# Compressed-branch prompt scores: one full-height matmul per query group against a block-diagonal key operand, with its storage, fill, handshake and softmax views

A Trainium2 kernel in raw Bass, reviewed for correctness before it was run.

## The reference

~~~python
import math, functools
import jax, jax.numpy as jnp
from jax import lax
import numpy as np
D_MODEL = 1024
BATCH = 1
SEQ = 512
DEPTH = 1
DEC_BATCH = 8
DEC_SEQ = 8
PAST_LEN = 256
PAGE_SIZE = 128
N_HEADS = 8
N_KV = 2
GROUP = N_HEADS // N_KV
HEAD_DIM = 64
ATTN_W = N_HEADS * HEAD_DIM
KV_W = N_KV * HEAD_DIM
CMP_LEN = 32
CMP_STRIDE = 16
SEL_LEN = 64
N_SEL = 8
WINDOW = 512
Q_BLOCK = 128
FORCE_BONUS = 1000.0
CONV_CH = D_MODEL // 2
CONV_WIDTH = 31
D_FF = 2816
FFN_CONV_WIDTH = 3
IN_W = ATTN_W + 6 * KV_W + 3 * N_HEADS + 2 * CONV_CH + 2 * D_MODEL
EPS = 1e-6
NEG = -1e30
TINY = 1e-30
kernel_name = "nsa_conformer_gated_hybrid_step"
def rmsnorm(x, g):
    x32 = x.astype(jnp.float32)
    y = x32 * lax.rsqrt(jnp.mean(x32 * x32, -1, keepdims=True) + EPS) * g.astype(jnp.float32)
    return y.astype(x.dtype)
def layernorm(x, g, b):
    x32 = x.astype(jnp.float32)
    mu = jnp.mean(x32, -1, keepdims=True)
    xc = x32 - mu
    var = jnp.mean(xc * xc, -1, keepdims=True)
    return (xc * lax.rsqrt(var + EPS) * g.astype(jnp.float32) + b.astype(jnp.float32)).astype(x.dtype)
def masked_softmax(s, mask):
    s = jnp.where(mask, s.astype(jnp.float32), NEG)
    m = jnp.max(s, -1, keepdims=True)
    e = jnp.where(mask, jnp.exp(s - m), 0.0)
    return e / jnp.maximum(jnp.sum(e, -1, keepdims=True), TINY)
def causal_dwconv(u_ext, w, b):
    C = u_ext.shape[-1]
    y = lax.conv_general_dilated(u_ext, w[:, None, :], (1,), 'VALID',
                                 dimension_numbers=('NWC', 'WIO', 'NWC'), feature_group_count=C)
    return y + b
def compress_blocks(k, w, b):
    B, T, G, HD = k.shape
    n_cmp = (T - CMP_LEN) // CMP_STRIDE + 1
    idx = (jnp.arange(n_cmp) * CMP_STRIDE)[:, None] + jnp.arange(CMP_LEN)[None, :]
    blk = jnp.transpose(k[:, idx], (0, 1, 3, 2, 4)).reshape(B, n_cmp, G, CMP_LEN * HD)
    return blk @ w + b
def sel_blocks(k):
    B, T, G, HD = k.shape
    n_slc = -(-T // SEL_LEN)
    k = jnp.pad(k, ((0, 0), (0, n_slc * SEL_LEN - T), (0, 0), (0, 0)))
    return jnp.transpose(k.reshape(B, n_slc, SEL_LEN, G, HD), (0, 3, 1, 2, 4))
def cmp_to_sel_map(n_cmp, n_slc):
    s = jnp.arange(n_cmp) * CMP_STRIDE
    e = s + CMP_LEN - 1
    js = jnp.arange(n_slc) * SEL_LEN
    je = js + SEL_LEN - 1
    return ((s[:, None] <= je[None, :]) & (e[:, None] >= js[None, :])).astype(jnp.float32)
def nsa_core(q, t, gates, kcmp, vcmp, cmp_end, sel_map, ks_blk, vs_blk, kw, vw, kw_pos):
    B, Tq = q.shape[:2]
    q = q * (HEAD_DIM ** -0.5)
    s_c = jnp.einsum('bqgrd,bngd->bqgrn', q, kcmp)
    p_c = masked_softmax(s_c, (cmp_end[None, :] <= t[:, None])[None, :, None, None, :])
    o_c = jnp.einsum('bqgrn,bngd->bqgrd', p_c.astype(vcmp.dtype), vcmp)
    imp = jnp.einsum('bqgrn,nj->bqgj', p_c, sel_map)
    n_slc = sel_map.shape[1]
    jb = jnp.arange(n_slc)
    cur = (t // SEL_LEN)[:, None]
    valid = (jb[None, :] * SEL_LEN) <= t[:, None]
    forced = (jb[None, :] == 0) | (jb[None, :] == cur) | (jb[None, :] == cur - 1)
    score = jnp.where(valid[None, :, None, :],
                      imp + FORCE_BONUS * forced[None, :, None, :].astype(jnp.float32), -1.0)
    n_top = min(N_SEL, n_slc)
    _, sel = lax.top_k(score, n_top)
    bi = jnp.arange(B)[:, None, None, None]
    gi = jnp.arange(N_KV)[None, None, :, None]
    k_s = ks_blk[bi, gi, sel]
    v_s = vs_blk[bi, gi, sel]
    kpos = sel[..., None] * SEL_LEN + jnp.arange(SEL_LEN)
    mask_s = (kpos <= t[None, :, None, None, None]).reshape(B, Tq, N_KV, 1, n_top * SEL_LEN)
    s_s = jnp.einsum('bqgrd,bqgnkd->bqgrnk', q, k_s).reshape(B, Tq, N_KV, GROUP, n_top * SEL_LEN)
    p_s = masked_softmax(s_s, mask_s).reshape(B, Tq, N_KV, GROUP, n_top, SEL_LEN)
    o_s = jnp.einsum('bqgrnk,bqgnkd->bqgrd', p_s.astype(v_s.dtype), v_s)
    dt = t[:, None] - kw_pos[None, :]
    mask_w = ((dt >= 0) & (dt <= WINDOW) & (kw_pos >= 0)[None, :])[None, :, None, None, :]
    s_w = jnp.einsum('bqgrd,bkgd->bqgrk', q, kw)
    p_w = masked_softmax(s_w, mask_w)
    o_w = jnp.einsum('bqgrk,bkgd->bqgrd', p_w.astype(vw.dtype), vw)
    return (gates[:, :, 0][..., None] * o_c + gates[:, :, 1][..., None] * o_s
            + gates[:, :, 2][..., None] * o_w)
def nsa_prompt(q, gates, kc, vc, ks, vs, kw, vw, phi):
    w_pk, b_pk, w_pv, b_pv = phi
    B, S = q.shape[:2]
    kcmp = compress_blocks(kc, w_pk, b_pk)
    vcmp = compress_blocks(vc, w_pv, b_pv)
    n_cmp = kcmp.shape[1]
    cmp_end = jnp.arange(n_cmp) * CMP_STRIDE + (CMP_LEN - 1)
    ks_blk = sel_blocks(ks)
    vs_blk = sel_blocks(vs)
    sel_map = cmp_to_sel_map(n_cmp, ks_blk.shape[2])
    kw_pad = jnp.pad(kw, ((0, 0), (WINDOW, 0), (0, 0), (0, 0)))
    vw_pad = jnp.pad(vw, ((0, 0), (WINDOW, 0), (0, 0), (0, 0)))
    nb = S // Q_BLOCK
    qb = q.reshape(B, nb, Q_BLOCK, N_KV, GROUP, HEAD_DIM).swapaxes(0, 1)
    gb = gates.reshape(B, nb, Q_BLOCK, 3, N_KV, GROUP).swapaxes(0, 1)
    def one_block(args):
        q_i, g_i, i = args
        start = i * Q_BLOCK
        t = start + jnp.arange(Q_BLOCK)
        kw_i = lax.dynamic_slice_in_dim(kw_pad, start, WINDOW + Q_BLOCK, axis=1)
        vw_i = lax.dynamic_slice_in_dim(vw_pad, start, WINDOW + Q_BLOCK, axis=1)
        kw_pos = start - WINDOW + jnp.arange(WINDOW + Q_BLOCK)
        return nsa_core(q_i, t, g_i, kcmp, vcmp, cmp_end, sel_map, ks_blk, vs_blk, kw_i, vw_i, kw_pos)
    o = lax.map(one_block, (qb, gb, jnp.arange(nb)))
    o = o.swapaxes(0, 1).reshape(B, S, ATTN_W)
    win = jnp.stack([kw, vw], 2)[:, -WINDOW:]
    return o, win
def nsa_sample(q, gates, kc, vc, ks, vs, kw, vw, phi, past, win_buf):
    w_pk, b_pk, w_pv, b_pv = phi
    P = past.shape[1]
    WB = win_buf.shape[1]
    Tq = q.shape[1]
    kc_all = jnp.concatenate([past[:, :, 0], kc], 1)
    vc_all = jnp.concatenate([past[:, :, 1], vc], 1)
    ks_all = jnp.concatenate([past[:, :, 2], ks], 1)
    vs_all = jnp.concatenate([past[:, :, 3], vs], 1)
    kcmp = compress_blocks(kc_all, w_pk, b_pk)
    vcmp = compress_blocks(vc_all, w_pv, b_pv)
    n_cmp = kcmp.shape[1]
    cmp_end = jnp.arange(n_cmp) * CMP_STRIDE + (CMP_LEN - 1)
    ks_blk = sel_blocks(ks_all)
    vs_blk = sel_blocks(vs_all)
    sel_map = cmp_to_sel_map(n_cmp, ks_blk.shape[2])
    new_w = jnp.stack([kw, vw], 2)
    win_all = jnp.concatenate([win_buf, new_w], 1)
    kw_pos = P - WB + jnp.arange(WB + Tq)
    t = P + jnp.arange(Tq)
    o = nsa_core(q, t, gates, kcmp, vcmp, cmp_end, sel_map, ks_blk, vs_blk,
                 win_all[:, :, 0], win_all[:, :, 1], kw_pos)
    return o.reshape(q.shape[0], Tq, ATTN_W), win_all[:, -WINDOW:]
def mixer_inputs(z, w_in):
    B, T = z.shape[:2]
    sizes = [ATTN_W] + [KV_W] * 6 + [3 * N_HEADS, 2 * CONV_CH]
    cuts = [int(c) for c in np.cumsum(sizes)]
    pieces = jnp.split(z @ w_in, cuts, axis=-1)
    q = pieces[0].reshape(B, T, N_KV, GROUP, HEAD_DIM)
    kc, vc, ks, vs, kw, vw = [p.reshape(B, T, N_KV, HEAD_DIM) for p in pieces[1:7]]
    g_nsa = jax.nn.sigmoid(pieces[7]).reshape(B, T, 3, N_KV, GROUP)
    u2 = pieces[8]
    u = u2[..., :CONV_CH] * jax.nn.sigmoid(u2[..., CONV_CH:])
    g_mrg = jax.nn.sigmoid(pieces[9]).reshape(B, T, 2, D_MODEL)
    return q, kc, vc, ks, vs, kw, vw, g_nsa, u, g_mrg
def conformer_conv(u, hist, conv_w, conv_b, ln_g, ln_b):
    ext = jnp.concatenate([hist, u], 1)
    y = jax.nn.silu(layernorm(causal_dwconv(ext, conv_w, conv_b), ln_g, ln_b))
    return y, ext[:, -(CONV_WIDTH - 1):]
def conv_ffn(z, hist, w_up, cw, cb, w_down):
    ext = jnp.concatenate([hist, z @ w_up], 1)
    h = causal_dwconv(ext, cw, cb)
    g, v = jnp.split(h, 2, axis=-1)
    return (jax.nn.gelu(g, approximate=True) * v) @ w_down, ext[:, -(FFN_CONV_WIDTH - 1):]
def trunk_layer(x, attend, conv_hist, ffn_hist, g_mix_pre, g_mix_post, g_ffn_pre, g_ffn_post, w_in,
                w_attn_out, conv_w, conv_b, conv_ln_g, conv_ln_b, w_conv_out, w_out, w_up,
                ffn_conv_w, ffn_conv_b, w_down):
    z = rmsnorm(x, g_mix_pre)
    q, kc, vc, ks, vs, kw, vw, g_nsa, u, g_mrg = mixer_inputs(z, w_in)
    o_attn, win_state = attend(q, g_nsa, kc, vc, ks, vs, kw, vw)
    o_conv, conv_state = conformer_conv(u, conv_hist, conv_w, conv_b, conv_ln_g, conv_ln_b)
    h = (g_mrg[:, :, 0] * (o_attn @ w_attn_out) + g_mrg[:, :, 1] * (o_conv @ w_conv_out)) @ w_out
    x = x + rmsnorm(h, g_mix_post)
    f, ffn_state = conv_ffn(rmsnorm(x, g_ffn_pre), ffn_hist, w_up, ffn_conv_w, ffn_conv_b, w_down)
    x = x + rmsnorm(f, g_ffn_post)
    kv_rows = jnp.stack([kc, vc, ks, vs], 2)
    return x, kv_rows, win_state, conv_state, ffn_state
def setup_inputs(seed: int = 0) -> dict:
    key = jax.random.key(seed)
    ks = list(jax.random.split(key, 32))
    f32 = jnp.float32
    def nrm(k, shape, scale):
        return jax.random.normal(k, shape, f32) * scale
    n_pages = PAST_LEN // PAGE_SIZE
    n_used = DEC_BATCH * n_pages
    n_phys = n_used + max(1, n_used // 4)
    win_buf = min(WINDOW, PAST_LEN)
    page_table = jax.random.permutation(ks[0], n_phys)[:n_used].reshape(DEC_BATCH, n_pages).astype(jnp.int32)
    return {
        "x_prompt": nrm(ks[1], (BATCH, SEQ, D_MODEL), 1.0),
        "x_sample": nrm(ks[2], (DEC_BATCH, DEC_SEQ, D_MODEL), 1.0),
        "cache_kv": nrm(ks[3], (DEPTH, n_phys, PAGE_SIZE, 4, N_KV, HEAD_DIM), 1.0),
        "state_kv_win": nrm(ks[4], (DEPTH, DEC_BATCH, win_buf, 2, N_KV, HEAD_DIM), 1.0),
        "state_conv": nrm(ks[5], (DEPTH, DEC_BATCH, CONV_WIDTH - 1, CONV_CH), 0.5),
        "state_ffn": nrm(ks[6], (DEPTH, DEC_BATCH, FFN_CONV_WIDTH - 1, 2 * D_FF), 1.0),
        "page_table": page_table,
        "norm_mix_pre": 1.0 + nrm(ks[7], (DEPTH, D_MODEL), 0.05),
        "norm_mix_post": 1.0 + nrm(ks[8], (DEPTH, D_MODEL), 0.05),
        "norm_ffn_pre": 1.0 + nrm(ks[9], (DEPTH, D_MODEL), 0.05),
        "norm_ffn_post": 1.0 + nrm(ks[10], (DEPTH, D_MODEL), 0.05),
        "w_in": nrm(ks[11], (DEPTH, D_MODEL, IN_W), D_MODEL ** -0.5),
        "w_phi_k": nrm(ks[12], (DEPTH, CMP_LEN * HEAD_DIM, HEAD_DIM), (CMP_LEN * HEAD_DIM) ** -0.5),
        "b_phi_k": nrm(ks[13], (DEPTH, HEAD_DIM), 0.02),
        "w_phi_v": nrm(ks[14], (DEPTH, CMP_LEN * HEAD_DIM, HEAD_DIM), (CMP_LEN * HEAD_DIM) ** -0.5),
        "b_phi_v": nrm(ks[15], (DEPTH, HEAD_DIM), 0.02),
        "w_attn_out": nrm(ks[16], (DEPTH, ATTN_W, D_MODEL), ATTN_W ** -0.5),
        "conv_w": nrm(ks[17], (DEPTH, CONV_WIDTH, CONV_CH), CONV_WIDTH ** -0.5),
        "conv_b": nrm(ks[18], (DEPTH, CONV_CH), 0.02),
        "conv_ln_g": 1.0 + nrm(ks[19], (DEPTH, CONV_CH), 0.05),
        "conv_ln_b": nrm(ks[20], (DEPTH, CONV_CH), 0.02),
        "w_conv_out": nrm(ks[21], (DEPTH, CONV_CH, D_MODEL), CONV_CH ** -0.5),
        "w_out": nrm(ks[22], (DEPTH, D_MODEL, D_MODEL), D_MODEL ** -0.5),
        "w_up": nrm(ks[23], (DEPTH, D_MODEL, 2 * D_FF), D_MODEL ** -0.5),
        "ffn_conv_w": nrm(ks[24], (DEPTH, FFN_CONV_WIDTH, 2 * D_FF), FFN_CONV_WIDTH ** -0.5),
        "ffn_conv_b": nrm(ks[25], (DEPTH, 2 * D_FF), 0.02),
        "w_down": nrm(ks[26], (DEPTH, D_FF, D_MODEL), D_FF ** -0.5),
    }
def reference(x_prompt, x_sample, cache_kv, state_kv_win, state_conv, state_ffn, page_table,
              norm_mix_pre, norm_mix_post, norm_ffn_pre, norm_ffn_post, w_in,
              w_phi_k, b_phi_k, w_phi_v, b_phi_v, w_attn_out, conv_w, conv_b, conv_ln_g, conv_ln_b,
              w_conv_out, w_out, w_up, ffn_conv_w, ffn_conv_b, w_down):
    B = x_prompt.shape[0]
    DB = x_sample.shape[0]
    xp, xs = x_prompt, x_sample
    kv_p, kv_s, win_p, win_s, conv_p, conv_s, ffn_p, ffn_s = [], [], [], [], [], [], [], []
    for l in range(DEPTH):
        lw = (norm_mix_pre[l], norm_mix_post[l], norm_ffn_pre[l], norm_ffn_post[l], w_in[l],
              w_attn_out[l], conv_w[l], conv_b[l], conv_ln_g[l], conv_ln_b[l], w_conv_out[l], w_out[l],
              w_up[l], ffn_conv_w[l], ffn_conv_b[l], w_down[l])
        phi = (w_phi_k[l], b_phi_k[l], w_phi_v[l], b_phi_v[l])
        attend_p = functools.partial(nsa_prompt, phi=phi)
        conv_h0 = jnp.zeros((B, CONV_WIDTH - 1, CONV_CH), xp.dtype)
        ffn_h0 = jnp.zeros((B, FFN_CONV_WIDTH - 1, 2 * D_FF), xp.dtype)
        xp, r_kv, r_win, r_conv, r_ffn = trunk_layer(xp, attend_p, conv_h0, ffn_h0, *lw)
        kv_p.append(r_kv); win_p.append(r_win); conv_p.append(r_conv); ffn_p.append(r_ffn)
        past = cache_kv[l][page_table].reshape(DB, -1, 4, N_KV, HEAD_DIM)
        attend_s = functools.partial(nsa_sample, phi=phi, past=past, win_buf=state_kv_win[l])
        xs, r_kv, r_win, r_conv, r_ffn = trunk_layer(xs, attend_s, state_conv[l], state_ffn[l], *lw)
        kv_s.append(r_kv); win_s.append(r_win); conv_s.append(r_conv); ffn_s.append(r_ffn)
    return (xp, xs, jnp.stack(kv_p), jnp.stack(kv_s), jnp.stack(win_p), jnp.stack(win_s),
            jnp.stack(conv_p), jnp.stack(conv_s), jnp.stack(ffn_p), jnp.stack(ffn_s))
_drawn_inputs = setup_inputs
def setup_inputs(seed=0):
    import zlib
    import numpy as np
    out = dict(_drawn_inputs(seed))
    spreads = {}
    factors = {'b_phi_k': 8.0, 'b_phi_v': 4.341, 'conv_ln_b': 3.728, 'ffn_conv_b': 3.388}
    for name, (base, spread) in spreads.items():
        noise = np.random.default_rng([zlib.crc32(name.encode()), seed]).standard_normal(out[name].shape)
        drawn = base * np.exp(spread * noise) if base else spread * noise
        out[name] = __import__('jax').numpy.asarray(drawn.astype(out[name].dtype))
    for name, factor in factors.items():
        out[name] = (out[name] * factor).astype(out[name].dtype)
    return out
~~~

## The kernel before

This version passed the check below.

Parts that the change does not touch are left out, as marked.

~~~python
from contextlib import ExitStack
import concourse.bass as bass
from concourse import mybir
F32 = mybir.dt.float32
F32R = mybir.dt.float32r
BF16 = mybir.dt.bfloat16
I32 = mybir.dt.int32
ALU = mybir.AluOpType
ACT = mybir.ActivationFunctionType
AX = mybir.AxisListType
P = 128
D = 1024
KT = D // P
SEQ = 512
DB, DT = 8, 8
NS = DB * DT
NT = SEQ + NS
TT = 5
HALF = NT // 2
PAST = 256
PAGE = 128
NPG = DB * PAST // PAGE
HEADS, KVH, G, HD = 8, 2, 4, 64
CL, CS = 32, 16
NCP = (SEQ - CL) // CS + 1
NCS = (PAST + DT - CL) // CS + 1
CC_T = SEQ + DB * PAST
NCALL = (CC_T - CL) // CS + 1
CH = 512
CT = CH // P
CW = 31
HIST = CW - 1
SB_S = HIST + DT
EXT = HIST + SEQ + DB * SB_S
FF = 2816
FT = FF // P
FW = 3
UEXT = 2 + SEQ + DB * (2 + DT)
CEXT = UEXT - 2
EPS = 1e-6
NEG = -1e30
TINY = 1e-30
OFF_KV = 512
OFF_GATE = OFF_KV + 6 * 128
OFF_GLU = OFF_GATE + 24
OFF_MRG = OFF_GLU + 2 * CH
IN_W = OFF_MRG + 2 * D
ROWS = [P] * 4 + [NS]
P_FW = 0
P_CW = P_FW + FW * 2 * FT
P_FB = P_CW + CW * CT
P_CB = P_FB + 2 * FT
P_GPRE = P_CB + CT
P_GFFN = P_GPRE + KT
P_LNG = P_GFFN + KT
P_LNB = P_LNG + CT
P_ALL = P_LNB + CT
S_GLU = 0
S_KV = S_GLU + 2 * CT
S_Q = S_KV + 6
S_GATE = S_Q + 4
S_G1 = S_GATE + 1
S_G0 = S_G1 + KT
S_MRG = S_G0 + KT
S_OUT = S_MRG + KT
S_UP = S_OUT + KT
S_DOWN = S_UP + 2 * FT
S_END = S_DOWN + FT
KV_SLOT = (2, 3, 0, 4, 1, 5)
S_CMP_K = S_KV + 1
S_CST = S_KV + 4
S_TOK = S_Q
S_GTOK = S_G1 + 1
S_GSEL = S_G1 + 3
S_VC = S_G1 + 5
LN_MEAN, LN_XC, LN_SQ, LN_VAR, LN_TAKE = (13, 29), (14, 30), (15, 31), (45, 47), (46, 48)
SEQ_GROUPS = [(0, 3), (3, 3), (6, 2)]
AHEAD = 1
# ... lines 79 to 86 left out
UNITS = [(4 + hf, 0, g, c) for hf in range(2) for c in (0, 1, 2) for g in range(KVH)]
UNITS += [(i, r, g, c) for i in (3, 2, 1, 0) for r in range(G) for c in (1, 2) for g in range(KVH)]
NU = len(UNITS)
NPAIR = NU // 2
LAST = [max(n for n, u in enumerate(UNITS) if u[0] == q) for q in range(6)]
LN_ADD = (4, 6, 8, 36, 38, 40)
LN_ROOT, LN_NORM, LN_SWISH = NU, NU, NU + 6
FIRST = [min(n for n, u in enumerate(UNITS) if u[0] == q) for q in range(6)]
# ... lines 95 to 99 left out
FILL = [(2, 2)] * 6 + [(1, 1)] * 16 + [(2, 1), (2, 1), (2, 0)] * 2 + [(2, 2)] * 10 + [(4, 4), (2, 2), (2, 2)]
# ... lines 101 to 103 left out
FILL_END = [min(p for p in range(len(FILL)) if fill_at(p, 1)[1] >= 8 * (j + 1)) for j in range(2 * KT)]
# ... lines 105 to 109 left out
def build_layer(nc, x_prompt, x_sample, cache_kv, state_kv_win, state_conv, state_ffn, page_table,
# ... lines 111 to 116 left out
    with ctx:
# ... lines 118 to 120 left out
        A = 0
        B = A + 2 * KT * NT
        C = B + 6 * 1024
        DD = C + 4 * NT
        E = DD + 6 * NT
        FV = E + TT * 768
        GK = FV + NPG * P
        H = GK + 2 * DB * PAST
        I = H + NPG * P
        J = I + 4096 + 2 * CC_T + 2 * 768
        K = J + CT * EXT + CT * NT + 8
# ... lines 132 to 200 left out
        junk3 = at("junk3", [P, D], F32, C + 2 * FT * NT + D)
        used = [K]
        def small(name, shape, dt=F32):
            cols = 1
            for d in shape[1:]:
                cols *= d
            if dt == BF16:
                cols = (cols + 1) // 2
            t = at(name, shape, dt, used[0])
            used[0] += (cols + 7) // 8 * 8
            return t
        ident = small("ident", [P, P])
# ... lines 213 to 218 left out
        rsel = small("rsel", [P, G])
        cneg = small("cneg", [P, 4, NCP])
        c01 = small("c01", [P, 4, NCP])
        mean_w = small("mean_w", [P, P])
        par = small("par", [P, P_ALL])
        bphi = small("bphi", [P, 2])
        ss = small("ss", [P, TT])
        ssh = small("ssh", [P, 2, TT])
        rstd = small("rstd", [P, TT])
        nmax = small("nmax", [P, NU])
        esum = small("esum", [P, NU])
        rinv = small("rinv", [P, NU])
        gtok = small("gtok", [P, TT, 24])
        gsel4 = small("gsel4", [P, 2, 6, G])
        gsel = small("gsel", [P, 2, 6])
        kcmp = small("kcmp", [P, NCP + DB * NCS])
        vcmpT = small("vcmpT", [P, NCP + DB * NCS])
        vcp = small("vcp", [NCP, P])
        vcs = small("vcs", [DB * NCS, P])
        qs = small("qs", [P, 2, P])
        cmax = small("cmax", [P, HEADS])
        csum = small("csum", [P, HEADS])
        cgate = small("cgate", [P, HEADS])
        ptab = small("ptab", [1, NPG], I32)
        pT3 = at("pT3", [P, 512], F32, used[0])
        sfT = small("sfT", [P, 2 * FT, 2 * DB])
        pT_at = [pT[:, 0, :], pT[:, 1, :], pT[:, 2, :], pT3[:, :]]
        assert base + 4 * used[0] <= nc.sbuf_usable_end, (base + 4 * used[0], nc.sbuf_usable_end)
        ps = ctx.enter_context(nc.psum_tensor("ps", [P, 8, 512], F32))
        pf = ps[:, :, :].rearrange("p b n -> p (b n)")
        LO = 512 - HALF
        def pair(q, a=0, b=NT, m=P):
            return pf[0:m, 1024 * q + LO + a:1024 * q + LO + b]
        def sem(name):
            return ctx.enter_context(nc.semaphore(name))
        raw_in = [sem("raw_in0"), sem("raw_in1")]
        hi_done = sem("hi_done")
        lo_done = sem("lo_done")
        slot_used = sem("slot_used")
        par_in = sem("par_in")
        scv_in = sem("scv_in")
        x_in = [sem(f"x_in{i}") for i in range(TT)]
        ptab_in = sem("ptab_in")
        bphi_in = sem("bphi_in")
        page_in = [sem("page_in0"), sem("page_in1")]
        phi_in = sem("phi_in")
        pool_init = sem("pool_init")
        const_ok = sem("const_ok")
        par_t = sem("par_t")
        par_ok = sem("par_ok")
# ... lines 269 to 285 left out
        conv_2 = sem("conv_2")
        conv_3 = sem("conv_3")
        conv_prod = sem("conv_prod")
        kv_ok = sem("kv_ok")
        cc_ok = sem("cc_ok")
        q_ok = sem("q_ok")
        gt_ok = sem("gt_ok")
        mid_t = sem("mid_t")
        gtok_ok = sem("gtok_ok")
        g1_ok = sem("g1_ok")
        g0_full = sem("g0_full")
        g0_ev = sem("g0_ev")
        ktok_t = sem("ktok_t")
        ktok_ok = sem("ktok_ok")
        cst_t = sem("cst_t")
        cst_ok = sem("cst_ok")
        cst_out = sem("cst_out")
        kv_out = sem("kv_out")
        win_out = sem("win_out")
        cmp_mm = sem("cmp_mm")
        cmp_ok = sem("cmp_ok")
        vc_t = sem("vc_t")
        vc_ok = sem("vc_ok")
        rsel_ok = sem("rsel_ok")
        gsel_mm = sem("gsel_mm")
        gsel_ok = sem("gsel_ok")
        qs_ok = sem("qs_ok")
        s_full = sem("s_full")
        nmax_ok = sem("nmax_ok")
        exp_ok = sem("exp_ok")
        rinv_ok = sem("rinv_ok")
        scaled = sem("scaled")
        pt_full = sem("pt_full")
        pt_part = sem("pt_part")
        pt_ok = sem("pt_ok")
        pt_odd = sem("pt_odd")
        pt_half = sem("pt_half")
        pv_done = sem("pv_done")
        cs_half = sem("cs_half")
        cs_full = sem("cs_full")
        cs_step = sem("cs_step")
        ce_in = sem("ce_in")
        ce_ok = sem("ce_ok")
        pc_ok = sem("pc_ok")
        pct_full = sem("pct_full")
        pct_ok = sem("pct_ok")
        oh_ok = sem("oh_ok")
        ol_ok = sem("ol_ok")
        ln_mean = sem("ln_mean")
        ln_sum = sem("ln_sum")
        ln_xc = sem("ln_xc")
        ln_sq = sem("ln_sq")
        ln_var = sem("ln_var")
        ln_step = sem("ln_step")
        ln_rs = sem("ln_rs")
        ln_xn = sem("ln_xn")
        silu_ok = sem("silu_ok")
        c_step = sem("c_step")
        m_attn = sem("m_attn")
        m_sig = sem("m_sig")
# ... lines 346 to 497 left out
        def _(pool):
            pool.sem_inc(h_mul, AHEAD)
            pool.dma_start(ptab[:, :], page_table.rearrange("b j -> (b j)").unsqueeze(0)).then_inc(ptab_in, 16)
            init = [0]
            def fill(t, v):
                pool.wait_ge(pool_init, init[0])
                nc.gpsimd.memset(t, v).then_inc(pool_init, 1)
                init[0] += 1
            def select(t, op, fillv, b0, pattern, cm):
                pool.wait_ge(pool_init, init[0])
                nc.gpsimd.affine_select(out=t, in_=t, compare_op=op, fill=fillv, base=b0, pattern=pattern,
                                        channel_multiplier=cm).then_inc(pool_init, 1)
                init[0] += 1
            fill(ident[:, :], 0.0)
            select(ident[:, :], ALU.not_equal, 1.0, 0, [[-1, P]], 1)
            pool.wait_ge(pool_init, init[0])
            nc.gpsimd.tensor_copy(identb[:, :], ident[:, :]).then_inc(const_ok, 1)
            pool.wait_ge(ptab_in, 16)
            def load_page(n):
# ... lines 517 to 524 left out
            load_page(1)
            fill(causal[:, :], 0.0)
            select(causal[:, :], ALU.is_ge, NEG, 0, [[-1, P]], 1)
            fill(rowsel[:, :, :], 1.0)
            for g in range(KVH):
                select(rowsel[g * HD:(g + 1) * HD, :, :].rearrange("k h p -> k (h p)"), ALU.is_equal, 0.0, 0,
                       [[-DT, DB], [0, G], [-1, DT]], 1)
            fill(newmask[:, :], 0.0)
            for g in range(KVH):
                rows = slice(g * HD, (g + 1) * HD)
                select(newmask[rows, :], ALU.is_ge, NEG, 0, [[-1, NS]], 1)
                select(newmask[rows, :], ALU.is_ge, NEG, DT - 1, [[DT, DB], [0, DT]], -1)
            fill(cmpmask[:, :], 0.0)
            for g in range(KVH):
                rows = slice(g * HD, (g + 1) * HD)
                select(cmpmask[rows, :], ALU.is_ge, NEG, 0, [[-DT, DB], [0, NCS]], 1)
                select(cmpmask[rows, :], ALU.is_ge, NEG, DT - 1, [[DT, DB], [0, NCS]], -1)
            fill(rselT[:, :], 1.0)
            select(rselT[:, :], ALU.is_equal, 0.0, 0, [[0, 4], [-1, G], [0, DT]], 1)
            fill(cneg[:, :, :], 0.0)
            select(cneg[:, :, :], ALU.is_ge, NEG, 1 - CL, [[P, 4], [-CS, NCP]], 1)
            fill(c01[:, :, :], 1.0)
            select(c01[:, :, :], ALU.is_ge, 0.0, 1 - CL, [[P, 4], [-CS, NCP]], 1)
            fill(phi[:, :, :], 0.0)
            pool.wait_ge(pool_init, init[0])
            nc.gpsimd.memset(mean_w[:, :], 1.0 / CH).then_inc(const_ok, 1)
            def load_phi(w):
                for g in range(KVH):
                    pool.dma_start(phi[g * HD:(g + 1) * HD, :, g * HD:(g + 1) * HD],
                                   w[0].rearrange("(l h) e -> h l e", h=HD)).then_inc(phi_in, 16)
            load_phi(w_phi_k)
            for g in range(KVH):
                for q, b in enumerate((b_phi_k, b_phi_v)):
                    pool.dma_start(bphi[g * HD:(g + 1) * HD, q:q + 1], b[0].unsqueeze(1)).then_inc(bphi_in, 16)
            for n in range(NPG):
                pool.wait_ge(page_in[n % 2], 32 * (n // 2 + 1))
                nc.gpsimd.tensor_copy(vsel[:, n, :], page[:, n % 2, 384:512]).then_inc(vcopy, 1)
                nc.gpsimd.tensor_copy(vwin[:, n, :], page[:, n % 2, 640:768]).then_inc(vcopy, 1)
                if n + 2 < NPG:
                    load_page(n + 2)
            pool.dma_start(wins_v[:, 0:PAST, :], state_kv_win[0].rearrange("b t a g h -> b t (a g h)"))\
                .then_inc(win_out, 16)
            for j in range(2):
                pool.wait_ge(kv_ok, j + 1)
                nc.gpsimd.tensor_copy(cc[:, j, :, 0:SEQ // CS],
                                      kvT[:, KV_SLOT[j], 0:SEQ].rearrange("p (a s) -> p s a", s=CS)).then_inc(cc_ok, 1)
            pool.wait_ge(cmp_mm, 1)
            load_phi(w_phi_v)
            for l in range(1, CW):
                pool.wait_ge(conv_prod, 2 * (l + 1))
                if l > 1:
                    pool.wait_ge(conv_3, l - 1)
                nc.gpsimd.tensor_tensor(yc[:, CT - 1, :], yc[:, CT - 1, :], cprod[:, l % 3, :], ALU.add)\
                    .then_inc(conv_3, 1)
            pool.wait_ge(gsel_ok, 1)
            for n, (q, r, g, c) in enumerate(UNITS):
                pool.wait_ge(rinv_ok, n + 1)
                gate = gtok[:, q, c * HEADS + g * G + r:c * HEADS + g * G + r + 1] if q < 4 \
                    else gsel[:, q - 4, c * KVH + g:c * KVH + g + 1]
                w = probs_at[n % 4][:, 0:width(n)]
                nc.gpsimd.tensor_scalar(w, w, rinv[:, n:n + 1], gate, ALU.mult, ALU.mult).then_inc(scaled, 1)
                if n in LN_ADD:
# ... lines 587 to 597 left out
                    nc.gpsimd.tensor_tensor(lnv[:, :], src[:, 0, :] if j % 3 == 0 else lnv[:, :], src[:, j % 3 + 1, :],
                                            ALU.add).then_inc(ln_sum, 1)
            pool.wait_ge(c_step, 2 * CT)
            pool.wait_ge(m_attn, 1)
# ... lines 602 to 605 left out
            for m in range(KT):
                pool.wait_ge(m_mul, 2 * m + 2)
                if m >= 2:
                    pool.wait_ge(m_ok, m - 1 + AHEAD)
                nc.gpsimd.tensor_tensor(msum[:, m % 2, :], ms[:, m % 2, 0, :], ms[:, m % 2, 1, :], ALU.add)\
                    .then_inc(m_sum, 1)
            pool.wait_ge(slot_used, S_OUT)
# ... lines 613 to 636 left out
        def _(act):
# ... lines 638 to 648 left out
            def hi(s):
# ... lines 650 to 652 left out
                n = KT * 24 if s == S_GATE else 1024
                nc.scalar.copy(wh[:, s % 2, 0:n], raw[:, s % 2, 0:n]).then_inc(hi_done, 1)
            for t in range(TT + 1):
                if t < TT:
# ... lines 657 to 664 left out
            for hf in range(2):
                act.dma_start(scv[0:4 * HIST, hf, :], state_conv[0, 4 * hf:4 * hf + 4].rearrange("b t c -> (b t) c"))\
                    .then_inc(scv_in, 16)
            hi(0)
            hi(1)
            act.wait_ge(par_ok, 2)
            act.wait_ge(sq_done, TT)
            for k in range(KT):
                act.wait_ge(z_full, k + 1)
                nc.scalar.activation(zh[:, k, :], pf[:, 1024 * (k % 4):1024 * (k % 4) + NT], ACT.Copy,
                                     scale=par[:, P_GPRE + k:P_GPRE + k + 1]).then_inc(zhi_ok, 1)
            def cmp_bias(j):
                dst = (kcmp, vcmpT)[j]
                act.wait_ge(cmp_mm, j + 1)
                bk = 4
                nc.scalar.activation(dst[:, 0:NCP], ps[:, bk, 0:NCP], ACT.Identity, bias=bphi[:, j:j + 1])\
                    .then_inc(cmp_ok, 1)
                nc.scalar.activation(
                    dst[:, NCP:].rearrange("p (b n) -> p b n", n=NCS),
                    ps[:, bk, SEQ // CS:SEQ // CS + DB * PAST // CS].rearrange("p (b n) -> p b n", b=DB)[:, :, 0:NCS],
                    ACT.Identity, bias=bphi[:, j:j + 1]).then_inc(cmp_ok, 1)
            def state_rows_out():
                act.wait_ge(vcopy, 2 * NPG)
                act.wait_ge(cst_t, 1)
                nc.scalar.copy(cst[96:96 + HIST, 2, :], ps[0:HIST, 5, :]).then_inc(cst_ok, 1)
                for q, (_, nb) in enumerate(SEQ_GROUPS):
                    act.wait_ge(cst_t, q + 2)
                    nc.scalar.copy(cst[0:nb * SB_S, q, :], ps[0:nb * SB_S, (6, 7, 4)[q], :]).then_inc(cst_ok, 1)
                act.wait_ge(cst_ok, 4)
                act.dma_start(conv_prompt[0, 0], cst[96:96 + HIST, 2, :]).then_inc(cst_out, 16)
                for b in range(DB):
                    r0 = (b % 3) * SB_S + DT
                    act.dma_start(conv_sample[0, b], cst[r0:r0 + HIST, b // 3, :]).then_inc(cst_out, 16)
            def kv_rows(i):
                act.wait_ge(ktok_t, i + 1)
                b0 = (6 if i < 4 else 4) * 512
                nc.scalar.copy(ktok[0:ROWS[i], i, :], pf[0:ROWS[i], b0:b0 + 768]).then_inc(ktok_ok, 1)
            def kv_rows_out(i):
                act.wait_ge(ktok_ok, i + 1)
                act.dma_start(kvp_v[i * P:(i + 1) * P, :], ktok[:, i, 0:512]).then_inc(kv_out, 16)
                act.dma_start(winp_v[i * P:(i + 1) * P, :], ktok[:, i, 512:768]).then_inc(kv_out, 16)
            def conv_products(l0, l1):
                for l in range(l0, l1):
# ... lines 708 to 722 left out
            def cmp_exp(i):
                act.wait_ge(ce_in, i + 1)
                if i >= 1:
                    act.wait_ge(pc_ok, i)
                nc.scalar.activation(se[:, :, :], sc[:, :, :], ACT.Exp).then_inc(ce_ok, 1)
            for s in range(S_G0):
                act.wait_ge(slot_used, s + 1)
# ... lines 730 to 737 left out
                elif s < S_Q:
                    nc.scalar.copy(kvT[:, KV_SLOT[s - S_KV], :], pair(e % 2)).then_inc(kv_ok, 1)
                elif s < S_GATE:
                    nc.scalar.mul(qT[:, s - S_Q, :], pair(e % 2), HD ** -0.5).then_inc(q_ok, 1)
                elif s == S_GATE:
                    nc.scalar.activation(gT[:, :], pair(e % 2, m=24), ACT.Sigmoid).then_inc(gt_ok, 1)
# ... lines 744 to 762 left out
                if s == S_GATE:
                    act.wait_ge(q_ok, G)
                    nc.scalar.copy(qs[:, :, :].rearrange("p h (b r t) -> p (h b) r t", r=G, t=DT),
                                   qT[:, :, SEQ:NT].rearrange("p r (b t) -> p b r t", t=DT)).then_inc(qs_ok, 1)
                if s == S_GTOK:
                    act.wait_ge(mid_t, 1)
                    nc.scalar.copy(gtok[:, 0:4, :], ps[:, 5, 0:96].rearrange("p (i c) -> p i c", c=24))\
                        .then_inc(gtok_ok, 1)
                    nc.scalar.copy(gtok[0:NS, 4, :], ps[0:NS, 5, 96:120]).then_inc(gtok_ok, 1)
                if s == S_VC:
                    act.wait_ge(vc_t, 1)
                    nc.scalar.copy(vcp[:, :], ps[0:NCP, 6, 256:256 + P]).then_inc(vc_ok, 1)
                    nc.scalar.copy(vcs[:, :], ps[0:DB * NCS, 6, 384:384 + P]).then_inc(vc_ok, 1)
            def gate_out(j):
                t = j // 2
# ... lines 778 to 785 left out
                else:
                    act.wait_ge(pv_done, LAST[5] + 1)
                nc.scalar.copy(g0_at[t][:, (j % 2) * HALF:(j % 2 + 1) * HALF], ps[:, 3, 0:HALF]).then_inc(g0_ev, 1)
            act.wait_ge(cst_out, 16 * (1 + DB))
            act.wait_ge(conv_3, CW - 1)
            for n in range(NU + 7):
# ... lines 792 to 798 left out
                if 0 <= m < NU and m % 2:
# ... lines 800 to 803 left out
                    if q < 4:
                        nc.scalar.copy(pT_at[m % 4][:, 0:width(m)], ps[:, 4 + m % 2, 0:width(m)]).then_inc(pt_odd, 1)
                    elif c == 0:
                        nc.scalar.copy(pT_at[m % 4][0:DB * NCS, 0:P], ps[0:DB * NCS, 4 + m % 2, 0:P])\
                            .then_inc(pt_odd, 1)
                    else:
                        nc.scalar.copy(pT_at[m % 4][:, 0:PAST], ps[:, 4 + m % 2, 0:PAST]).then_inc(pt_half, 1)
                        nc.scalar.copy(pT_at[m % 4][0:NS, PAST:PAST + P], ps[0:NS, 4 + m % 2, PAST:PAST + P])\
                            .then_inc(pt_odd, 1)
# ... lines 813 to 866 left out
            for st in range(2, 8):
                s = S_OUT + st
                act.wait_ge(raw_in[s % 2], raw_value(s))
                act.wait_ge(slot_used, S_MRG)
                nc.scalar.copy(out_w(st)[0], raw[:, s % 2, :]).then_inc(hi_done, 1)
            def square(i, half, s_end, junk_i, done):
                if half == 1 and i < TT - 1:
# ... lines 874 to 896 left out
            def z2_high(n):
# ... lines 898 to 903 left out
                if n == 3:
                    act.wait_ge(z2_ok, 3)
                nc.scalar.copy(high, src).then_inc(z2_hi, 1)
            for t in range(6):
                if t < 3:
# ... lines 909 to 931 left out
            with act.Fori(0, FT) as i:
                for j in range(2):
                    b = (S_UP + j) % 2
                    act.wait_ge(raw_in[b], 16 * i + raw_value(S_UP + j + 2))
                    act.wait_ge(slot_used, 2 * i + (S_UP + j + 1))
                    nc.scalar.copy(wh[:, b, :], raw[:, b, :]).then_inc(hi_done, 1)
                    act.wait_ge(cv_step, 6 * i + AHEAD)
                    nc.scalar.copy(u[:, j, 2:2 + SEQ], pair(j, 0, SEQ)).then_inc(u_ev[j], 1)
                    nc.scalar.copy(u[:, j, 2 + SEQ:UEXT].rearrange("p (b t) -> p b t", t=DT + 2)[:, :, 2:DT + 2],
                                   pair(j, SEQ, NT).rearrange("p (b t) -> p b t", t=DT)).then_inc(u_ev[j], 1)
                act.wait_ge(cv_step, 6 * i + 3 + AHEAD)
                nc.scalar.activation(cv[:, 0, :], cv[:, 0, :], ACT.Gelu_apprx_tanh).then_inc(act_ok, 1)
            for kc in range(FT // 2):
                hi(S_DOWN + kc + 2)
                for q in range(2 * kc, min(2 * kc + 2, 11)):
                    act.wait_ge(ul_t, q + 1)
                    nc.scalar.copy(ustage[:, q * 512:(q + 1) * 512], ps[0:18, 5 + q % 3, :]).then_inc(ul_ev, 1)
            act.wait_ge(ffn_out, 32)
            act.wait_ge(gp2_in, 16)
# ... lines 951 to 966 left out
        def _(dve):
# ... lines 968 to 975 left out
            for t in range(TT + 1):
                if t < TT:
                    m = ROWS[t]
                    dve.wait_ge(sq_done, t + 1)
                    nc.vector.tensor_scalar(ss[0:m, t:t + 1], ss[0:m, t:t + 1], 1.0 / D, EPS, ALU.mult, ALU.add)\
                        .then_inc(rs_step, 1)
                    dve.wait_ge(rs_step, 2 * t + 1)
# ... lines 983 to 1015 left out
            def conv_taps(done, tiles, l0, l1):
                for l in range(l0, l1):
                    for part in range(2):
                        for n, c in enumerate(tiles):
                            w, src, dst = tap(c, l, part)
                            if l == 0:
                                if part == 0 and n == 0:
                                    dve.wait_ge(hist_ok, 2 * CT)
                                    dve.wait_ge(ext0, 1)
                                    dve.wait_ge(glu_p, tiles[-1] + 1)
                                    dve.wait_ge(glu_ok, tiles[-1] + 1)
                                nc.vector.tensor_scalar(dst, src, w, par[:, P_CB + c:P_CB + c + 1], ALU.mult,
                                                        ALU.add).then_inc(done, 1)
                            else:
                                dve.wait_ge(done, (2 * (l - 1) + part) * len(tiles) + n + 1)
                                nc.vector.scalar_tensor_tensor(dst, src, w, dst, ALU.mult, ALU.add)\
                                    .then_inc(done, 1)
            cstep = [0]
            def link(ins):
                cstep[0] += 1
                ins.then_inc(cs_step, 1)
                dve.wait_ge(cs_step, cstep[0])
            def cmp_soft(i):
                dve.wait_ge(cs_full, i + 1)
                link(nc.vector.tensor_tensor(
                    sc[:, :, :], ps[:, 7, 0:HEADS * 32].rearrange("p (h n) -> p h n", n=32)[:, :, 0:NCP],
                    cneg[:, 3 - i, :].unsqueeze(1).broadcast_to([P, HEADS, NCP]), ALU.add))
                link(nc.vector.tensor_reduce(cmax[:, :], sc[:, :, :], AX.X, ALU.max))
                nc.vector.tensor_tensor(sc[:, :, :], sc[:, :, :],
                                        cmax[:, :].unsqueeze(2).broadcast_to([P, HEADS, NCP]),
                                        ALU.subtract).then_inc(ce_in, 1)
            def cmp_norm(i):
                dve.wait_ge(ce_ok, i + 1)
                if i >= 1:
                    dve.wait_ge(pct_full, 2 * i)
                link(nc.vector.tensor_tensor(se[:, :, :], se[:, :, :],
                                             c01[:, 3 - i, :].unsqueeze(1).broadcast_to([P, HEADS, NCP]), ALU.mult))
                link(nc.vector.tensor_reduce(csum[:, :], se[:, :, :], AX.X, ALU.add))
                link(nc.vector.tensor_scalar(csum[:, :], csum[:, :], TINY, None, ALU.max))
                link(nc.vector.reciprocal(csum[:, :], csum[:, :]))
                link(nc.vector.tensor_tensor(cgate[:, :], csum[:, :], gtok[:, 3 - i, 0:HEADS], ALU.mult))
                nc.vector.tensor_tensor(sm[:, :, :], se[:, :, :],
                                        cgate[:, :].unsqueeze(2).broadcast_to([P, HEADS, NCP]),
                                        ALU.mult).then_inc(pc_ok, 1)
            def cmp_turn(i, hf):
                dve.wait_ge(pct_full, 2 * i + hf + 1)
                if i >= 2:
                    dve.wait_ge(pv_done, LAST[3 - (i - 2)] + 1)
                nc.vector.tensor_copy(pcT[:, i % 2, 4 * hf:4 * hf + 4, :].rearrange("p h t -> p (h t)"),
                                      ps[0:NCP, 7, :]).then_inc(pct_ok, 1)
            for s in range(S_G0):
                if s < S_G0 - 1:
# ... lines 1068 to 1087 left out
                if s == S_GSEL:
# ... lines 1089 to 1091 left out
                    for hf in range(2):
                        nc.vector.tensor_tensor(
                            gsel4[:, hf], ps[:, 5, 128 + 32 * hf:128 + 32 * hf + 24].rearrange("p (c r) -> p c r", r=G),
                            rsel[:, :].unsqueeze(1).broadcast_to([P, 6, G]), ALU.mult).then_inc(rsel_ok, 1)
                    dve.wait_ge(rsel_ok, 3)
                    nc.vector.tensor_reduce(gsel[:, :, :].rearrange("p h c -> p (h c)"),
                                            gsel4[:, :, :, :].rearrange("p h c r -> p (h c) r"), AX.X, ALU.add)\
                        .then_inc(gsel_ok, 1)
            dve.wait_ge(cst_out, 16 * (1 + DB))
# ... lines 1101 to 1215 left out
            def mean_square(i, sq, pre, step):
# ... lines 1217 to 1219 left out
                nc.vector.scalar_tensor_tensor(ss[0:m, i:i + 1], ssh[0:m, 1, i:i + 1], 1.0 / D, ssh[0:m, 0, i:i + 1],
                                               ALU.mult, ALU.add).then_inc(step, 1)
                dve.wait_ge(step, 2 * i + 1)
                nc.vector.reciprocal(ss[0:m, i:i + 1], ss[0:m, i:i + 1]).then_inc(step, 1)
            def add_normed(i, src, rs, ev, ok):
# ... lines 1225 to 1227 left out
                nc.vector.scalar_tensor_tensor(x1[0:m, i, :], src[0:m, i, :], rstd[0:m, i:i + 1], x1[0:m, i, :],
                                               ALU.mult, ALU.add).then_inc(ok, 1)
            def scaled_out(i):
                dve.wait_ge(o_sq, i + 1)
# ... lines 1232 to 1237 left out
            def add_out(i):
# ... lines 1239 to 1241 left out
                nc.vector.scalar_tensor_tensor(x1[0:m, i, :], hb[0:m, i, :], rstd[0:m, i:i + 1], x1[0:m, i, :],
                                               ALU.mult, ALU.add).then_inc(x1_ok, 1)
            def mean_x1(i):
                dve.wait_ge(sq3, i + 1)
# ... lines 1246 to 1291 left out
            with dve.Fori(0, FT) as i:
                for j in range(2):
# ... lines 1294 to 1312 left out
                    nc.vector.tensor_scalar(cv[:, j, :], u[:, j, 0:CEXT], par[:, bass.ds(t + P_FW, 1)],
                                            par[:, bass.ds(t + P_FB, 1)], ALU.mult, ALU.add).then_inc(cv_step, 1)
                    for l in (1, 2):
                        dve.wait_ge(cv_step, 6 * i + 3 * j + l + AHEAD)
                        nc.vector.scalar_tensor_tensor(cv[:, j, :], u[:, j, l:l + CEXT],
                                                       par[:, bass.ds(t + P_FW + l * 2 * FT, 1)],
                                                       cv[:, j, :], ALU.mult, ALU.add).then_inc(cv_step, 1)
                dve.wait_ge(h_mul, 2 * i + 2 + AHEAD)
                nc.vector.tensor_scalar(hh[:, bass.ds(i, 1), :], hs[:, :].unsqueeze(1), 1.0, None, ALU.mult)\
# ... lines 1322 to 1341 left out
        def _(pe):
# ... lines 1343 to 1347 left out
            def tile(q, slot, k0, kn, src, m=P, view=None, halves=(0, 1)):
# ... lines 1349 to 1360 left out
                return last
            pe.wait_ge(const_ok, 1)
            pe.wait_ge(par_in, 16 * 9)
            nc.tensor.transpose(ps[:, 6, 0:P], par_raw[:, 0, :], ident[:, :])
# ... lines 1365 to 1411 left out
            def state_rows():
# ... lines 1413 to 1415 left out
                for q, (b0, nb) in enumerate(SEQ_GROUPS):
                    if q == 2:
                        pe.wait_ge(cmp_ok, 2)
                    for c in range(CT):
                        c0 = HIST + SEQ + b0 * SB_S
# ... lines 1421 to 1423 left out
            def kv_rows(i):
                if i == 0:
                    pe.wait_ge(kv_ok, 6)
                    pe.wait_ge(cst_ok, 4)
                elif i < 4:
                    pe.wait_ge(ktok_ok, i)
                else:
                    pe.wait_ge(cmp_ok, 4)
                for j in range(6):
                    c0 = (6 if i < 4 else 4) * 512 + j * P
                    mm = nc.tensor.transpose(pf[0:ROWS[i], c0:c0 + P], kvT[:, KV_SLOT[j], i * P:i * P + ROWS[i]], ident[:, :])
                mm.then_inc(ktok_t, 1)
            def cmp_scores(i):
                q0 = (3 - i) * P
                if i == 0:
                    pe.wait_ge(cmp_ok, 4)
                else:
                    pe.wait_ge(pct_ok, 2 * i)
                if i in (1, 2):
                    pe.wait_ge(ln_xc, CT * i)
                if i == 3:
                    pe.wait_ge(ln_step, 2)
                for h in range(HEADS):
                    g, r = h // G, h % G
                    if h == G:
                        pe.wait_ge(cs_half, i + 1)
                    mm = nc.tensor.matmul(ps[:, 7, h * 32:h * 32 + NCP], qT[g * HD:(g + 1) * HD, r, q0:q0 + P],
                                          kcmp[g * HD:(g + 1) * HD, 0:NCP], start=True, stop=True)
                    if h == G - 1:
                        mm.then_inc(cs_half, 1)
                mm.then_inc(cs_full, 1)
            z = (zh, zl)
            for s in range(S_G0):
                pe.wait_ge(lo_done, s + 1)
                if s >= 2:
                    t = s - 2
                    if t < S_KV and t % 2 == 0:
                        pe.wait_ge(sg_ok, t // 2 + 1)
                    elif t < S_KV:
                        pe.wait_ge(glu_p, t // 2 + 1)
                        pe.wait_ge(glu_ok, t // 2 + 1)
                    elif t < S_Q:
                        pe.wait_ge(kv_ok, t - S_KV + 1)
                    elif t < S_GATE:
                        pe.wait_ge(q_ok, t - S_Q + 1)
                    elif t == S_GATE:
                        pe.wait_ge(gt_ok, 1)
                    else:
                        pe.wait_ge(g1_ok, t - S_G1 + 1)
                if s == S_GATE:
                    vh = wh[:, s % 2, 0:KT * 24].rearrange("p (k n) -> p k n", n=24)
# ... lines 1475 to 1498 left out
                if s == S_GSEL:
                    pe.wait_ge(const_ok, 2)
                    pe.wait_ge(gtok_ok, 2)
                    nc.tensor.transpose(ps[:, 5, 256:256 + G], rselT[:, :], ident[0:G, 0:G])
                    for hf in range(2):
                        mm = nc.tensor.matmul(ps[:, 5, 128 + 32 * hf:128 + 32 * hf + 24], rowsel[0:NS, hf, :],
                                              gtok[0:NS, 4, :], start=True, stop=True)
                    mm.then_inc(gsel_mm, 1)
                if s == S_VC:
                    pe.wait_ge(cmp_ok, 4)
                    nc.tensor.transpose(ps[0:NCP, 6, 256:256 + P], vcmpT[:, 0:NCP], ident[:, :])
                    nc.tensor.transpose(ps[0:DB * NCS, 6, 384:384 + P], vcmpT[:, NCP:], ident[:, :]).then_inc(vc_t, 1)
            def gate(x0, x1):
                for x in range(x0, x1):
# ... lines 1513 to 1531 left out
            def scores(p):
# ... lines 1533 to 1550 left out
                if c == 0:
                    for rows, bk in heads:
                        nc.tensor.matmul(ps[:, bk, 0:w], qs[rows, hf, :], kcmp[rows, NCP:], start=True, stop=False)
                    for rows, bk in heads:
                        nc.tensor.matmul(ps[:, bk, 0:w], rowsel[rows, hf, :], cmpmask[rows, :], start=False,
                                         stop=True).then_inc(s_full, 1)
                    return
                for b in range(4):
# ... lines 1559 to 1711 left out
            pe.wait_ge(m_mul, 2 * KT - 2)
            def out_mm(i, kc, half, used=False):
                w = [v.rearrange("p (k n) -> p k n", n=512) for v in out_w(2 * kc + half)]
                for kk in range(2):
# ... lines 1716 to 1791 left out
_INS = ["x_prompt", "x_sample", "cache_kv", "state_kv_win", "state_conv", "state_ffn", "page_table",
# ... lines 1793 to 1795 left out
_OUTS = [(1, SEQ, D), (DB, DT, D), (1, 1, SEQ, 4, KVH, HD), (1, DB, DT, 4, KVH, HD), (1, 1, SEQ, 2, KVH, HD),
         (1, DB, PAST + DT, 2, KVH, HD), (1, 1, HIST, CH), (1, DB, HIST, CH), (1, 1, FW - 1, 2 * FF),
         (1, DB, FW - 1, 2 * FF)]
def kernel(**inputs):
# ... lines 1800 to 1805 left out
    for name in _INS:
        a = _np.ascontiguousarray(inputs[name])
        arrays[f"in_{name}_dram"] = a
        args.append(nc.dram_tensor(f"in_{name}_dram", a.shape, _mybir.dt.from_np(a.dtype), kind="ExternalInput").ap())
    for i, shape in enumerate(_OUTS):
        args.append(nc.dram_tensor(f"out_{i}_dram", shape, _mybir.dt.float32, kind="ExternalOutput").ap())
# ... lines 1812 to 1815 left out
~~~

## The change

The compressed-attention scores of each prompt tile were eight 64-row matmuls, with a semaphore round trip between the two KV heads because they use different row halves of the array. The change builds `kblk`, a block-diagonal copy of the compressed keys, so one 128-row matmul per `r` yields both KV heads side by side. That leaves four matmuls per tile and removes `cs_half`. `cmp_soft` reads the new (r, g, n) order through a rearranged view, and `kblk` takes existing scratch space rather than new SBUF.

~~~diff
--- before.py
+++ after.py
@@ -240,8 +240,9 @@
         csum = small("csum", [P, HEADS])
         cgate = small("cgate", [P, HEADS])
         ptab = small("ptab", [1, NPG], I32)
         pT3 = at("pT3", [P, 512], F32, used[0])
+        kblk = at("kblk", [P, KVH, 32], F32, used[0])
         sfT = small("sfT", [P, 2 * FT, 2 * DB])
         pT_at = [pT[:, 0, :], pT[:, 1, :], pT[:, 2, :], pT3[:, :]]
         assert base + 4 * used[0] <= nc.sbuf_usable_end, (base + 4 * used[0], nc.sbuf_usable_end)
         ps = ctx.enter_context(nc.psum_tensor("ps", [P, 8, 512], F32))
@@ -303,8 +304,9 @@
         kv_out = sem("kv_out")
         win_out = sem("win_out")
         cmp_mm = sem("cmp_mm")
         cmp_ok = sem("cmp_ok")
+        kblk_ok = sem("kblk_ok")
         vc_t = sem("vc_t")
         vc_ok = sem("vc_ok")
         rsel_ok = sem("rsel_ok")
         gsel_mm = sem("gsel_mm")
@@ -320,9 +322,8 @@
         pt_ok = sem("pt_ok")
         pt_odd = sem("pt_odd")
         pt_half = sem("pt_half")
         pv_done = sem("pv_done")
-        cs_half = sem("cs_half")
         cs_full = sem("cs_full")
         cs_step = sem("cs_step")
         ce_in = sem("ce_in")
         ce_ok = sem("ce_ok")
@@ -545,8 +546,9 @@
             select(cneg[:, :, :], ALU.is_ge, NEG, 1 - CL, [[P, 4], [-CS, NCP]], 1)
             fill(c01[:, :, :], 1.0)
             select(c01[:, :, :], ALU.is_ge, 0.0, 1 - CL, [[P, 4], [-CS, NCP]], 1)
             fill(phi[:, :, :], 0.0)
+            fill(kblk[:, :, :], 0.0)
             pool.wait_ge(pool_init, init[0])
             nc.gpsimd.memset(mean_w[:, :], 1.0 / CH).then_inc(const_ok, 1)
             def load_phi(w):
                 for g in range(KVH):
@@ -682,8 +684,14 @@
                 nc.scalar.activation(
                     dst[:, NCP:].rearrange("p (b n) -> p b n", n=NCS),
                     ps[:, bk, SEQ // CS:SEQ // CS + DB * PAST // CS].rearrange("p (b n) -> p b n", b=DB)[:, :, 0:NCS],
                     ACT.Identity, bias=bphi[:, j:j + 1]).then_inc(cmp_ok, 1)
+                if j == 0:
+                    act.wait_ge(const_ok, 2)
+                    act.wait_ge(cmp_ok, 2)
+                    for g in range(KVH):
+                        rows = slice(g * HD, (g + 1) * HD)
+                        nc.scalar.copy(kblk[rows, g, 0:NCP], kcmp[rows, 0:NCP]).then_inc(kblk_ok, 1)
             def state_rows_out():
                 act.wait_ge(vcopy, 2 * NPG)
                 act.wait_ge(cst_t, 1)
                 nc.scalar.copy(cst[96:96 + HIST, 2, :], ps[0:HIST, 5, :]).then_inc(cst_ok, 1)
@@ -1037,10 +1045,11 @@
                 dve.wait_ge(cs_step, cstep[0])
             def cmp_soft(i):
                 dve.wait_ge(cs_full, i + 1)
                 link(nc.vector.tensor_tensor(
-                    sc[:, :, :], ps[:, 7, 0:HEADS * 32].rearrange("p (h n) -> p h n", n=32)[:, :, 0:NCP],
-                    cneg[:, 3 - i, :].unsqueeze(1).broadcast_to([P, HEADS, NCP]), ALU.add))
+                    sc[:, :, :].rearrange("p (g r) n -> p g r n", g=KVH),
+                    ps[:, 7, 0:HEADS * 32].rearrange("p (r g n) -> p g r n", r=G, n=32)[:, :, :, 0:NCP],
+                    cneg[:, 3 - i, :].unsqueeze(1).unsqueeze(1).broadcast_to([P, KVH, G, NCP]), ALU.add))
                 link(nc.vector.tensor_reduce(cmax[:, :], sc[:, :, :], AX.X, ALU.max))
                 nc.vector.tensor_tensor(sc[:, :, :], sc[:, :, :],
                                         cmax[:, :].unsqueeze(2).broadcast_to([P, HEADS, NCP]),
                                         ALU.subtract).then_inc(ce_in, 1)
@@ -1442,16 +1451,12 @@
                 if i in (1, 2):
                     pe.wait_ge(ln_xc, CT * i)
                 if i == 3:
                     pe.wait_ge(ln_step, 2)
-                for h in range(HEADS):
-                    g, r = h // G, h % G
-                    if h == G:
-                        pe.wait_ge(cs_half, i + 1)
-                    mm = nc.tensor.matmul(ps[:, 7, h * 32:h * 32 + NCP], qT[g * HD:(g + 1) * HD, r, q0:q0 + P],
-                                          kcmp[g * HD:(g + 1) * HD, 0:NCP], start=True, stop=True)
-                    if h == G - 1:
-                        mm.then_inc(cs_half, 1)
+                pe.wait_ge(kblk_ok, 2)
+                for r in range(G):
+                    mm = nc.tensor.matmul(ps[:, 7, r * 64:(r + 1) * 64], qT[:, r, q0:q0 + P],
+                                          kblk[:, :, :].rearrange("p g n -> p (g n)"), start=True, stop=True)
                 mm.then_inc(cs_full, 1)
             z = (zh, zl)
             for s in range(S_G0):
                 pe.wait_ge(lo_done, s + 1)
~~~

## The check

The check is the build for the chip, then a run in the instruction-level simulator with its race detector on. The run must end, and the outputs must be finite and agree with the reference within bounds. The ways it can end:

A. it passes
B. a data race: two accesses to the same memory (SBUF, PSUM or DRAM) that nothing orders, a PSUM bank conflict among them
C. a semaphore race: a wait that different increments can meet, or an increment or clear that is not ordered with a wait and can change what the wait sees
D. deadlock or hang: instructions wait on each other for ever, whether the build finds the cycle, the simulator stops, or the run times out
E. NaN or inf turns up in an output or on the way
F. wrong values: finite, but they differ from the reference by more than the check allows
G. a read of memory that was never written or still holds another tile's data, or an access out of bounds
H. the build refuses the kernel: no space, an operand or instruction that the hardware rules do not allow, or a check of the builder such as low-precision accumulation
I. the chip stops the program with an error

## The review, before the run

**Least trusted: where `kblk` lives and how long it must live.** `pT3 = at("pT3", [P, 512], F32, used[0])`, `kblk = at("kblk", [P, KVH, 32], F32, used[0])` and `sfT` all start at the same offset. `kblk` covers columns 0–63 of `pT3` on all 128 partitions. It is filled once by Pool, then written once by ACT in `cmp_bias(0)`. Every `cmp_scores(i)`, i = 0..3, reads it.

`pT3` is `pT_at[3]`, the transposed-probability slot of every unit with m % 4 == 3. ACT writes it for odd units with `nc.scalar.copy(pT_at[m % 4]...)`. The first such unit is m = 3. `UNITS` begins with 12 sample units, and unit 3 is (4, 0, 1, 1). Its c = 1 branch writes `[:, 0:PAST]`, which is 256 columns on all partitions and so covers all of `kblk`.

`cmp_scores(1)` and `(2)` wait for `ln_xc` at 4 and 8, and `(3)` waits for `ln_step`. Those belong to the layer norm interleaved with the units: `LN_ADD` is 4, 6, 8, 36, 38, 40, `LN_MEAN` is 13 and 29, `LN_XC` is 14 and 30, `LN_VAR` is 45 and 47. So `cmp_scores(1)` cannot come before about pair 7 or 8, `(2)` not before 15 or 16, and `(3)` not before about 24. By then units 3, 7 and 11 and later ones have gone through `pT3`. Nothing rebuilds `kblk`, and `kblk_ok >= 2` stays satisfied forever. Prompt tiles 2, 1 and 0 are therefore scored against probabilities instead of keys.

**Is the overlap also unordered?** PE transposes a pair, ACT copies the odd unit, and PE waits for `pt_odd` before PV. `FILL` has 41 entries for 38 pairs, which suggests transposes two pairs behind the scores and PV three behind.

A `pT3` copy belongs to an odd pair p'. It is open from the transposes in trip p'+2 until PV in trip p'+3. Unit 11 (p' = 5) is open from trip 7 after its transposes until PV in trip 8. That is where `cmp_scores(1)` can first run after `ln_xc`.

Whether `kblk_ok`, `pct_ok` or `ln_xc` orders PE's `kblk` read against that copy cannot be told from the printed lines. The call sites are not shown. If each call sits outside such a window, PE's own waits order the accesses and the fault shows only as wrong values.

**Size of the value error.** True logits have spread near 1. Wrong keys change most of the compressed output for 384 of 512 prompt rows, well beyond rounding. The data stays finite, so NaN is unlikely.

**Checked and safe:**
- First fill: `fill(kblk)` precedes the `pool_init` wait before `mean_w`, whose increment makes `const_ok` 2. ACT waits for that before the diagonal copies. Column 31 of each block and the off-diagonal blocks are zero.
- Source: ACT waits `cmp_ok >= 2`, after both `kcmp` writes. The two copies bring `kblk_ok` to 2, and PE waits for 2.
- No cycle: `const_ok` 2 is issued before `load_phi(w_phi_k)`, which the first compression needs anyway.
- Layout: output column r·64 + g·32 + n matches `"p (r g n) -> p g r n"`, and `sc` splits as (g r), so h = g·4 + r as before. The `cneg` broadcast gives [P, 2, 4, 31], three free dimensions.
- PSUM: four disjoint 64-column outputs in bank 7, each a complete group with `start=True, stop=True`. All use the full 128 rows, so the row-tile collision that `cs_half` guarded is gone. The Trainium skill's page "PSUM — Partial Sum Buffer" describes that hazard between row tiles.
- `cs_full` still rises once per tile, matching `cs_full >= i + 1`. The removed semaphore has no waiter in the shown code.
- `cmp_scores(0)`, if early, finishes before the transposes that allow unit 3's `pT3` copy.
- Space: the alias adds no bytes, so the assert is unaffected.

The aliasing cannot give correct results. The open point is whether the race detector objects before the comparison. The first possible trips of the later calls fall where a `pT3` copy may still be in flight, which favours the race.

Chances: A 3%, B 52%, C 1%, D 1%, E 1%, F 38%, G 2%, H 2%, I 0%.

Forecast: B

## The result

The version read memory that it had not written, or went out of bounds.

~~~text
RuntimeError: Attempt to read data for sbuf tensor kblk_155 (id: 112) accessed memory that's potentially conflicting with
  - pT3_154 (line 120, 
~~~

## The repair

A later version passed the same check. Against the failing version:

~~~diff
--- before.py
+++ after.py
@@ -235,19 +235,19 @@
         vcmpT = small("vcmpT", [P, NCP + DB * NCS])
         vcp = small("vcp", [NCP, P])
         vcs = small("vcs", [DB * NCS, P])
         qs = small("qs", [P, 2, P])
         cmax = small("cmax", [P, HEADS])
         csum = small("csum", [P, HEADS])
         cgate = small("cgate", [P, HEADS])
         ptab = small("ptab", [1, NPG], I32)
         pT3 = at("pT3", [P, 512], F32, used[0])
-        kblk = at("kblk", [P, KVH, 32], F32, used[0])
+        kblk = at("kblk", [P, KVH, 32], F32, used[0] + 512)
         sfT = small("sfT", [P, 2 * FT, 2 * DB])
         pT_at = [pT[:, 0, :], pT[:, 1, :], pT[:, 2, :], pT3[:, :]]
         assert base + 4 * used[0] <= nc.sbuf_usable_end, (base + 4 * used[0], nc.sbuf_usable_end)
         ps = ctx.enter_context(nc.psum_tensor("ps", [P, 8, 512], F32))
         pf = ps[:, :, :].rearrange("p b n -> p (b n)")
         LO = 512 - HALF
         def pair(q, a=0, b=NT, m=P):
             return pf[0:m, 1024 * q + LO + a:1024 * q + LO + b]
         def sem(name):
~~~

## Why

**The fault.** Two tensors are placed at the same offset:

`pT3 = at("pT3", [P, 512], F32, used[0])`
`kblk = at("kblk", [P, KVH, 32], F32, used[0])`

`pT3` takes columns 0–511 from `used[0]`. `kblk` takes 2 × 32 = 64 columns, which are columns 0–63 of `pT3` on all 128 partitions.

`kblk` is built only once. Pool zeroes it with `fill(kblk[:, :, :], 0.0)`, and ACT copies the two diagonal blocks in `cmp_bias(0)`. It is needed four times, once in each `cmp_scores(i)`. The guard `pe.wait_ge(kblk_ok, 2)` only says that the two diagonal copies happened. Since `kblk_ok` never falls, the guard cannot tell that the bytes have since been reused.

**The overwrite.** `pT_at[3]` is `pT3`, so every unit with m % 4 == 3 writes it. `UNITS` runs (4,0,0,0), (4,0,1,0), (4,0,0,1), (4,0,1,1), so unit 3 has q = 4 and c = 1. It takes the branch `nc.scalar.copy(pT_at[m % 4][:, 0:PAST], ...)`, which is 256 columns on all partitions. All of `kblk` is replaced.

**The read.** The printed waits prove that at least one read comes after that copy:
- `cmp_scores(3)` waits for `pct_ok` at 6, so it needs both halves of `cmp_turn` for i = 0, 1 and 2.
- `cmp_turn(2, ...)` waits for `pv_done` at `LAST[3] + 1`. The sample units are 0–11 and those of prompt tile 3 are 12–27, so this value is 28.
- As its uses show, `pv_done` counts units. PV of unit 3 cannot run before its probabilities have been copied into `pT3`.

So by `cmp_scores(3)` at the latest, the bytes under `kblk` are `pT3` data. The matmul that reads `kblk[:, :, :].rearrange("p g n -> p (g n)")` is the only printed read of `kblk`. The simulator refuses such a matmul's read of bytes that now belong to another tensor, and its message names exactly this pair, `kblk_155` against `pT3_154`. The printed part of the message speaks of conflicting memory and says nothing of a missing order between the read and the copy.

**The repair.** It changes one line: `kblk` moves to `used[0] + 512`, so it takes columns 512–575. `pT3` ends at 511, the two are disjoint, and no unit's copy reaches the keys. This cures the fault, because the keys now survive between the calls.

`kblk` still lies inside `sfT`, which has 44 × 16 = 704 columns from the same offset, so no SBUF is added. That overlap, like the older one of `pT3` with `sfT`, is acceptable only if nothing is written to `sfT` between the other tensor's first write and its last read; for `kblk` that last read is the last score matmul. The lines that write `sfT` are left out, and the passing run is the evidence for it.

The block-diagonal matmul, the (r, g, n) view in `cmp_soft`, the `kblk_ok` handshake and the removal of `cs_half` are untouched in the passing version. None of them is at fault.

**Not settled.** The message is cut off and does not name the instruction or the value of i. The call sites of `cmp_scores` are left out, so the refused read may have come in an earlier call than `cmp_scores(3)`. Nor is it shown whether an unordered read and copy also existed; the run stopped at the refusal.

## On a chip

Yes, it would do harm, though this was not run on a chip. Nothing shown suggests that hardware tracks which tensor owns a byte, so the matmul would take transposed probabilities as keys and give finite but wrong compressed scores for at least prompt tile 0 (i = 3). This rests on the code: the shared offset and the `pct_ok` and `pv_done` waits.

## The review in hindsight

The review named the cause. It found the shared offset, worked out that unit 3 covers all of `kblk`, and saw that nothing rebuilds it while `kblk_ok` stays satisfied. It then chose B and gave G 2%.

The step that went wrong is "The open point is whether the race detector objects before the comparison." That weighed two checks as the likely ones to meet the stale bytes. The simulator also refuses this score matmul's read of bytes that another tensor has since taken over, and that check needs no missing order. The review's own finding, a `kblk` read after a `pT3` write at the same address, is exactly that case.

The timing argument leaned on inferred positions from `FILL` and the `LN_` tables. The chain from `pct_ok` at 6 to `pv_done` at 28 was printed. Given that PV of a unit follows its copy, it gives an overwritten read without any call site, one that is ordered after unit 3's copy and that the simulator's rule refuses all the same.

## What to carry to other kernels

When a new tensor is laid over scratch space, compare its whole lifetime, from first write to last read, with every write to the other tensors at that address, and its own writes with their lifetimes; a semaphore that marks the first write does not protect later reads. Work out the overlap in columns and find a wait chain that puts an overwrite before a read. If the read comes after the overwrite, the simulator can refuse it as another tensor's data, even when waits order the two.
